# A change to a kernel

A Trainium2 kernel in raw Bass. Each change is traced through the code before it is run; then its result is given, and at the end why.

## The inputs

From the reference program:

~~~python
D_MODEL = 2048
BATCH = 1
SEQ = 256
DEPTH = 1
CHUNK = 64
Q_BLOCK = 128
N_MIXERS = 3
RMS_EPS = 1e-6
SB_HEADS = 16
SB_HEAD_DIM = D_MODEL // SB_HEADS
HG_HEADS = 16
HG_KEY_DIM = D_MODEL // HG_HEADS
HG_VAL_DIM = D_MODEL // HG_HEADS
HG_WIDTH = HG_HEADS * HG_KEY_DIM
MLA_HEADS = 16
MLA_NOPE = 128
MLA_ROPE = 64
MLA_V = 128
MLA_Q_RANK = 768
MLA_KV_RANK = 512
ROPE_THETA = 10000.0
D_FF = 4 * D_MODEL
LEFT_CHUNKS = 8
BAND = LEFT_CHUNKS + 1
MIX_WIDTH = D_MODEL
ATTN_WIDTH = MIX_WIDTH // 2
POOL_WIDTH = MIX_WIDTH - ATTN_WIDTH
HEAD_DIM = 128
N_HEADS = ATTN_WIDTH // HEAD_DIM
REL_CLIP = 128
POOL_WINDOWS = (2, 4, 8, 16)
N_POOL_GROUPS = len(POOL_WINDOWS)
POOL_GROUP = POOL_WIDTH // N_POOL_GROUPS
IN_WIDTH = 3 * ATTN_WIDTH + POOL_WIDTH
D_FF_2 = 5632
CONV_WIDTH = 3
NORM_EPS = 1e-6
_drawn_inputs = setup_inputs
def setup_inputs(seed=0):
    out = dict(first_inputs(seed))
    for name, value in second_inputs(seed + 1).items():
        if name != "x":
            out[name + "_2"] = value
    return out
def setup_inputs(seed=0):
    import zlib
    import numpy as np
    out = dict(_drawn_inputs(seed))
    spreads = {}
    factors = {'norm_mix': 3.372,
     'norm_mlp': 2.848,
     'pre_mix_g_2': 3.315,
     'rel_bias_2': 4.647,
     'pool_scale_2': 3.78,
     'post_mix_g_2': 3.456,
     'pre_ffn_g_2': 3.311,
     'conv_b_2': 6.974,
     'post_ffn_g_2': 4.804}
    for name, (base, spread) in spreads.items():
        noise = np.random.default_rng([zlib.crc32(name.encode()), seed]).standard_normal(out[name].shape)
        drawn = base * np.exp(spread * noise) if base else spread * noise
        out[name] = __import__('jax').numpy.asarray(drawn.astype(out[name].dtype))
    for name, factor in factors.items():
        out[name] = (out[name] * factor).astype(out[name].dtype)
    return out
~~~

## The kernel

This version passes the check below. Parts that the changes do not touch are left out, as marked.

~~~python
import concourse.bass as bass
from concourse import mybir
from contextlib import ExitStack
F32 = mybir.dt.float32
F32R = mybir.dt.float32r
ALU = mybir.AluOpType
ACT = mybir.ActivationFunctionType
MAX_X = mybir.AxisListType.X
KT = 16
TOK = 256
STRIP = 512
NRAW = 6
NW = 5
LEAD = NW - 1
HELD = 5
EPS = 1e-6
QSCALE = 128.0 ** -0.5
WINDOWS = (2, 4, 8, 16)
BLOCKS = ((0, 0), (0, 1), (1, 1))
SPANS = ((slice(0, 128), 0), (slice(128, 384), 4))
ALL8 = tuple(range(8))
QUARTERS = {"s0": 2, "s1": 2, "s2": 2, "s3": 1}
class Plan:
    def __init__(self, sem):
        self.sem, self.sems, self.count = sem, {}, {}
        self.steps, self.later_steps, self.at = [], {}, 0
        self.pieces = []
    def done(self, name, by=1):
        if name not in self.sems:
            self.sems[name], self.count[name] = self.sem(f"s_{name}"), 0
        self.count[name] += by
        return self.sems[name], self.count[name]
    def step(self, kind, **kw):
        self.steps.append(dict(kind=kind, **kw))
        return self.steps[-1]
    def after(self, i, job, ahead=False):
        jobs = self.later_steps.setdefault(i, [])
        jobs.insert(0 if ahead else len(jobs), job)
    def later(self, n, job):
        i, left = self.at, 4 * n
        while left > 0:
            i += 1
            left -= QUARTERS.get(self.pieces[i]["kind"], 4) if i < len(self.pieces) else 4
        self.after(i, job)
def plan_program(sem):
    p = Plan(sem)
    step, done, after, later = p.step, p.done, p.after, p.later
    free = {n: [] for n in ("QK1", "T0", "T1", "E", "zs", "set0", "set1", "set2", "mT", "qk0", "qk1", "v0", "v1", "A0", "A1", "sums")}
    st = {}
    now = [0]
    taken = []
    def side_set():
        assert not taken
        return 2
    ident0, tri0, ones0 = done("const_set"), done("const_set"), done("const_set")
    ident, tri = done("const_cut"), done("const_cut")
    step("consts", set=(ident0, tri0, ones0), cut=(ident, tri))
    tx = [done(f"x{c}", 16) for c in range(8)]
    gain = done("gains", 16)
    step("load_gains", done=gain)
    step("load_x", c=0, done=tx[0])
    step("warm_up", ones=ones0)
    step("ready_sqrt", need=ones0)
    tri_r, ones_r = done("const_round"), done("const_round")
    step("round_consts", tri=tri, ones=ones0, done=(tri_r, ones_r))
    tile_hl = [None] * KT
    strips, set_of = [0], {}
    def first_tiles(a, b):
        for j in range(a, b):
            hi, lo = done("tile_hi"), done("tile_lo")
            step("gain_tile", j=j, gain="mix", need=[tx[j // 2], gain], hi=hi, lo=lo)
            tile_hl[j] = lo
    def strip(w, col, ks, mov, tiles, evac, koff=0):
        first = len(p.pieces)
        strips[0] += 1
        for n, kp in enumerate(ks):
            src = (w, "rows", kp * 256, col)
            p.pieces.append(dict(src=src, shape=2, mov=mov, kt=2 * (kp - koff), tiles=tiles, kind="N", first=n == 0,
                                 start=(n == 0, n == 0), last=n == len(ks) - 1, evac=evac, early=None, strip=strips[0]))
        return first
    def strip_pair(w, s4, ks, tail, mov, tiles, evacs, koff=0, sevens=(), fold=None):
        plain = [kp for kp in ks if kp not in sevens]
        first, n = len(p.pieces), len(plain) - tail
        for i in range(2):
            strip(w, (s4 + i) * STRIP, plain, mov, tiles, evacs[i], koff)
        a, b = p.pieces[first:first + len(plain)], p.pieces[first + len(plain):]
        if not sevens:
            p.pieces[first:] = a[:n] + b[:n] + a[n:] + b[n:]
            return first
        b[0]["first"], b[0]["start"] = False, (False, True)
        lead, gap = (4, 3) if tail else (2, 3 if len(plain) > 7 else 2)
        rest = a[lead:n] + b[:n] if tail else a[lead:n - 1] + b[:2] + a[n - 1:] + b[2:]
        p.pieces[first:] = a[:lead]
        for m, kp in enumerate(sevens):
            seven(w, s4, kp, mov, tiles, (a[0]["strip"], b[0]["strip"]), koff, m, m == 0, fold if m == len(sevens) - 1 else None)
            p.pieces += rest[gap * m:gap * m + gap] if m < len(sevens) - 1 else rest[gap * m:]
        p.pieces += a[n:] + b[n:] if tail else []
        order = [q["strip"] if q["kind"] == "N" else 0 for q in p.pieces[first:]]
        assert max(j for j, k in enumerate(order) if k == 0) < max(j for j, k in enumerate(order) if k == a[0]["strip"])
        assert min(j for j, k in enumerate(order) if k == 0) < min(j for j, k in enumerate(order) if k == b[0]["strip"])
        return first
    def seven(w, s4, kp, mov, tiles, pair, koff, m, opens, fold):
        for i, kind in enumerate(("s0", "s1", "s2", "s3")):
            src = (w, "rows", kp * 256, (s4 + i) * STRIP) if i < 2 else None
            p.pieces.append(dict(src=src, shape=2, mov=mov, kt=2 * (kp - koff), tiles=tiles, kind=kind, m=m, first=False,
                                 opens=opens, last=False, evac=None, early=None, strip=None, pair=pair,
                                 fold=fold if i == 3 else None, closes=fold is not None))
    def squares(n, buf, need, odd="T1"):
        name = odd if n % 2 else "E"
        sq, half = done("sq_squared"), done("sq_halved")
        quart = done("sq_quartered") if n else None
        total = done("sq_total")
        step("squares", n=n, src=buf, buf=name, need=need, free=list(free[name]), zs_free=list(free["zs"]),
             sq=sq, half=half, quart=quart, total=total, before=st.get("total") if n else None)
        free[name] = [total]
        st["total"] = total
    def rms(name, col):
        s = side_set()
        total, mean, root = done("rms_total"), done("rms_mean"), done("rms_root")
        rec, sq, prod = done("rms_rec"), done("rms_rec"), done("rms_rec")
        r, scaled = done("rms_r"), done("rms_r")
        step("rms", set=s, col=col, need=st["total"], free=list(free[f"set{s}"]), ones=ones0,
             total=total, mean=mean, root=root, rec=rec, sq=sq, prod=prod, r=r, scaled=scaled)
        free["zs"], free[f"set{s}"] = [total], [mean]
        st[name + "c"] = scaled
    mixed_tokens = {}
    def mix_tokens(mov, src, k, n, need):
        d = [done("token_mixed") for c in range(4)]
        hi, lo = done("mixed_hi"), done("mixed_lo")
        step("mix_tokens", mov=mov, src=src, k=k, n=n, need=[*need, *free["sums"]], d=d, hi=hi)
        free["sums"] = [lo]
        later(1, lambda: step("mix_low", mov=mov, k=k, n=n, hi=hi, lo=lo))
        for j in range(k, k + n):
            mixed_tokens[mov, j] = lo
        return d[3]
    def fold_into(to, s4, fresh=False):
        def f(sets, k):
            copied = done("fold_copied")
            marks = [done("folded") for i in range(5 if fresh else 8)]
            step("fold", to=to, s4=s4, k=k, sums_free=list(free["sums"]), copied=copied, marks=marks, fresh=fresh)
            def second():
                step("fold_rest", to=to, s4=s4, marks=marks, fresh=fresh)
                free["sums"], free["set2"] = [marks[-1]], [marks[-1]]
                st["fold", s4], st["fold", s4 + 1] = marks[-1], marks[-1]
                taken.clear()
            later(1, second)
        return f
    def row_squares(n, need, gained=False):
        sq = [done("row_squared") for t in range(2)]
        step("row_squares", n=n, need=need, gained=gained, t0_free=list(free["T0"]), done=sq)
        free["T0"], st["rows_sq"] = [sq[1]], sq[1]
        return sq
    def row_norm(into):
        total, mean, root = done("row_total"), done("rms_mean"), done("rms_root")
        rec, sq, prod, r = done("rms_rec"), done("rms_rec"), done("rms_rec"), done("rms_r")
        step("row_norm", need=st["rows_sq"], total=total, mean=mean, root=root, rec=rec, sq=sq, prod=prod, r=r)
        st[into] = r
    def row_pair():
        total, mean = done("row_total", 2), done("rms_mean", 2)
        first = dict(root=done("rms_root"), rec=done("rms_rec"), sq=done("rms_rec"), prod=done("rms_rec"), r=done("rms_r"))
        square, moved, mean2 = done("rms_moved"), done("rms_moved"), done("rms_mean")
        second = dict(root=done("rms_root"), rec=done("rms_rec"), sq=done("rms_rec"), prod=done("rms_rec"), r=done("rms_r"))
        both, scaled = done("rms_r"), done("rms_r")
        step("row_pair", need=st["rows_sq"], total=total, mean=mean, first=first,
             square=square, moved=moved, mean2=mean2, second=second, both=both, scaled=scaled)
        st["r3c"], st["r4c"] = first["r"], scaled
    def turn(n, gain_name, need):
        s = side_set()
        turned = [done("rows_turned") for i in range(3)]
        hi = [done("tile_hi") for j in range(4)]
        lo = [done("tile_lo") for j in range(4)]
        step("turn", n=n, set=s, gain=gain_name, tiles=(0, 1, 2, 3), need=[*need, ident, *free[f"set{s}"]], added=None,
             turned=turned, hi=hi, lo=lo)
        free[f"set{s}"] = [lo[3]]
        tile_hl[4 * n:4 * n + 4] = lo
# ... lines 176 to 254 left out
    def sb_scores(g):
        def f():
# ... lines 257 to 263 left out
            def halves():
                hi, lo = done("sb_hi"), done("sb_lo")
                step("sb_halves", g=g, need=[cut, *free[f"A{g % 2}"]], hi=hi, lo=lo)
# ... lines 267 to 270 left out
    def sb_weights(g):
        def f():
# ... lines 273 to 277 left out
            st["A", g] = cut
        return f
    oHL_tiles = [None] * KT
    def values(g, blk):
        def f():
            s = side_set()
            mm, hi, lo = done("val_mm"), done("val_hi"), done("val_lo")
            step("values", g=g, blk=blk, set=s, need=[st["v", g], st["A", g], *free[f"set{s}"]], mm=mm, hi=hi, lo=lo)
            free[f"v{g % 2}"], free[f"A{g % 2}"] = [mm], [mm]
# ... lines 287 to 360 left out
        loaded, cut = done("bias", 16), done("bias_cut")
# ... lines 362 to 370 left out
    for c, n in enumerate((6, 5, 5)):
# ... lines 372 to 375 left out
        for s4 in (0, 2):
            evacs = [evac_rows(s4 + m, "pre2" if c == 2 else None, load_bias if c == 2 and s4 + m == 3 else None)
                     for m in range(2)]
            i = strip_pair("mlp_w2", s4, tuple(range(2 * at, 2 * (at + n))), 0 if s4 else 2, "hid1", hid_tiles, evacs, koff=2 * at,
# ... lines 380 to 466 left out
    def sm_turn(g):
        def f():
            turned = done("probs_turned")
            step("sm_turn", g=g, need=[st["sp", g], *free[f"A{g % 2}"]], done=turned)
            free["zs"], st["A", g] = [turned], turned
# ... lines 472 to 539 left out
    def evac_conv(j, which, t0, last, at_first):
        n = next_trip()
        def f(s, k):
# ... lines 543 to 562 left out
            def gated(c):
# ... lines 564 to 568 left out
                step("gate", need=[c, st["gelu"]], done=g)
# ... lines 570 to 763 left out
def build(nc, A, out):
    with ExitStack() as ctx:
        def sb(name, shape, dt=F32):
            return ctx.enter_context(nc.sbuf_tensor(name, shape, dt))
# ... lines 768 to 786 left out
        ps = [ctx.enter_context(nc.psum_tensor(f"ps{i}", [128, n, 512], F32)) for i, n in enumerate((2, 2, 4))]
        def area(*specs):
            with ExitStack() as phase:
                return [phase.enter_context(nc.sbuf_tensor(n, sh, dt)) for n, sh, dt in specs]
        E_lo, = area(("E_lo", [128, 1536], F32R))
        E = sb("E", [128, 1536])
        def attention_area(n):
            return area((f"A{n}", [128, 2, 4, 384], F32), (f"vb{n}", [128, 4096 // 2], F32),
# ... lines 795 to 806 left out
        wsum = sb("wsum", [128, 3, STRIP])
        halves = wsum[:, :, :].rearrange("p j n -> p (j n)")
# ... lines 809 to 844 left out
        p = plan_program(lambda name: ctx.enter_context(nc.semaphore(name)))
# ... lines 846 to 869 left out
        def source(q):
            w, how, at, col = q["src"]
            if how == "rows":
                return A[w][0][at:at + 256, col:col + STRIP].rearrange("(t p) n -> p t n", p=128)
            return A[w][0][at:at + 2].rearrange("g (t p) n -> p (g t) n", p=128)
        def sync_program(e):
            made = {}
            sent = 0
            for st in p.steps:
                k = st["kind"]
                if k == "load_x":
                    c = st["c"]
                    e.dma_start(x_chunk(c), A["x"][c]).then_inc(st["done"][0], 16)
                elif k == "load_rows":
                    t, cs = st["c"] // 4, slice(st["c"] % 4 * STRIP, (st["c"] % 4 + 1) * STRIP)
                    e.dma_start(xN[:, t, cs], A["x_rows"][t * 128:(t + 1) * 128, cs]).then_inc(st["done"][0], 16)
# ... lines 886 to 914 left out
                elif k == "load_half":
                    i, t = st["i"], st["t"]
                    w, _, at, col = pieces[i]["src"]
                    e.dma_start(rawv[:, i, t * STRIP:(t + 1) * STRIP],
                                A[w][0][at + 128 * t:at + 128 * (t + 1), col:col + STRIP]).then_inc(st["done"][0], 16)
                elif k == "load_conv":
                    e.dma_start(conv[:, :, :].rearrange("p j n -> p (j n)"), A["conv"]).then_inc(st["done"][0], 16)
# ... lines 922 to 936 left out
        def scalar_program(e):
# ... lines 938 to 942 left out
            for st in p.steps:
                k = st["kind"]
                if k == "load_gains":
                    e.dma_start(gains[:, 0:72], A["gains"]).then_inc(st["done"][0], 16)
                elif k == "fold":
# ... lines 948 to 950 left out
                    e.activation(wsum[:, 0, :], ps[2][:, 3, :], ACT.Copy).then_inc(st["copied"][0], 1)
# ... lines 952 to 1006 left out
                elif k == "row_of_gains":
                    name, dst = {"final": ("final_norm", final_row), "mixed": ("post_mix_g_2", mixed_row[:, :]),
                                 "last": ("post_ffn_g_2", g_row[:, :])}[st["name"]]
                    src = bass.AP(tensor=A[name].tensor, offset=0, ap=[[0, 128], [1, 2048]])
# ... lines 1011 to 1080 left out
                elif k == "load_bias":
                    e.wait_ge(*st["need"])
                    e.dma_start(vb2[:, :], A["rel_band"]).then_inc(st["loaded"][0], 16)
# ... lines 1084 to 1155 left out
        def vector_program(e):
# ... lines 1157 to 1171 left out
            for st in p.steps:
# ... lines 1173 to 1195 left out
                elif k == "weight_sums":
# ... lines 1197 to 1200 left out
                    e.tensor_tensor(wsum[:, 0, :], a[:, 0, :], b[:, 0, :], ALU.add).then_inc(made[1][0], 1)
                    e.tensor_tensor(b[:, 0, :], b[:, 0, :], b[:, 1, :], ALU.add).then_inc(made[3][0], 1)
                    e.wait_ge(*made[1])
                    e.tensor_tensor(wsum[:, 1, :], wsum[:, 0, :], b[:, 1, :], ALU.add).then_inc(made[2][0], 1)
                    e.wait_ge(*made[2])
                    e.tensor_tensor(wsum[:, 2, :], wsum[:, 1, :], a[:, 1, :], ALU.add).then_inc(made[4][0], 1)
# ... lines 1207 to 1223 left out
                elif k in ("fold", "fold_rest"):
# ... lines 1225 to 1227 left out
                    if k == "fold":
                        e.wait_ge(*st["copied"])
                        e.tensor_tensor(wsum[:, 0, :], P[:, 0, :], wsum[:, 0, :], ALU.add).then_inc(m[0][0], 1)
                        if st["fresh"]:
                            e.tensor_copy(x[:, 0, a], P[:, 0, :]).then_inc(m[1][0], 1)
                            e.wait_ge(*m[0])
                            e.tensor_tensor(x[:, 1, a], P[:, 2, :], wsum[:, 0, :], ALU.add).then_inc(m[2][0], 1)
                        else:
                            e.tensor_tensor(x[:, 0, a], x[:, 0, a], P[:, 0, :], ALU.add).then_inc(m[1][0], 1)
                            e.wait_ge(*m[0])
                            e.tensor_tensor(wsum[:, 1, :], P[:, 2, :], wsum[:, 0, :], ALU.add).then_inc(m[2][0], 1)
                            e.tensor_tensor(wsum[:, 2, :], P[:, 1, :], wsum[:, 0, :], ALU.subtract).then_inc(m[3][0], 1)
                    elif st["fresh"]:
                        e.tensor_tensor(x[:, 0, b], P[:, 1, :], wsum[:, 0, :], ALU.subtract).then_inc(m[3][0], 1)
                        e.wait_ge(*m[2])
                        e.tensor_tensor(x[:, 1, b], P[:, 1, :], x[:, 1, a], ALU.subtract).then_inc(m[4][0], 1)
                    else:
                        e.wait_ge(*m[3])
                        e.tensor_tensor(wsum[:, 0, :], P[:, 1, :], wsum[:, 1, :], ALU.subtract).then_inc(m[4][0], 1)
                        e.tensor_tensor(x[:, 1, a], x[:, 1, a], wsum[:, 1, :], ALU.add).then_inc(m[5][0], 1)
                        e.tensor_tensor(x[:, 0, b], x[:, 0, b], wsum[:, 2, :], ALU.add).then_inc(m[6][0], 1)
                        e.wait_ge(*m[4])
                        e.tensor_tensor(x[:, 1, b], x[:, 1, b], wsum[:, 0, :], ALU.add).then_inc(m[7][0], 1)
# ... lines 1251 to 1367 left out
                elif k == "means":
# ... lines 1369 to 1371 left out
                    for j in range(2):
                        g = 2 * st["u"] + j
                        tiles, B = slice(2 * j, 2 * j + 2), bufs[g % 2]
                        tail, head, less = st["m"][j]
                        e.scalar_tensor_tensor(out=B[:, tiles, 16:TOK], in0=B[:, tiles, 16:TOK], scalar=1.0 / WINDOWS[g],
                                               in1=E4[:, tiles, 16:TOK], op0=ALU.mult, op1=ALU.subtract).then_inc(tail[0], 1)
# ... lines 1378 to 1380 left out
                        e.wait_ge(*tail)
# ... lines 1382 to 1440 left out
                    mean, r, y, h = moments(slice(0, 2))
                    e.wait_ge(*st["sq"][1])
                    e.wait_ge(*st["part"])
                    e.scalar_tensor_tensor(out=mean, in0=row_sums[:, :, 3], scalar=1.0 / 2048, in1=rs[:, 22:24], op0=ALU.mult,
                                           op1=ALU.add).then_inc(st["mean"][0], 1)
                    newton(st, cols["a"], slice(0, 2), st["sq2"])
                elif k == "conv_older":
                    C = E4 if st["which"] else Z4
                    n0 = st["which"] * 44 + 4 * st["j"]
                    for d, marks in ((1, st["d1"]), (2, st["d2"])):
                        for a in range(2):
                            m = st["m0"] + a
                            e.wait_ge(*(st["c"][m] if d == 1 else st["d1"][a]))
                            e.scalar_tensor_tensor(out=C[:, m, d:TOK], in0=T1[:, m, 0:TOK - d],
                                                   scalar=conv[:, 2 - d, n0 + m:n0 + m + 1], in1=C[:, m, d:TOK], op0=ALU.mult,
                                                   op1=ALU.add).then_inc(marks[a][0], 1)
                elif k == "gate":
                    for t in st["need"]:
                        e.wait_ge(*t)
                    e.tensor_tensor(E4, E4, Z4, ALU.mult).then_inc(st["done"][0], 1)
                elif k == "gate_low":
                    t0 = st["t0"]
                    e.wait_ge(*st["hi"])
                    e.tensor_tensor(hid2[:, t0:t0 + 4, TOK:2 * TOK], E4, hid2[:, t0:t0 + 4, 0:TOK].bitcast(F32),
                                    ALU.subtract).then_inc(st["lo"][0], 1)
                elif k == "y_first":
                    if st["folded"]:
                        e.wait_ge(*st["folded"])
                    for t in range(2):
                        e.wait_ge(*st["mm"][t])
                        cs = slice(st["s4"] * STRIP, (st["s4"] + 1) * STRIP)
                        if st["folded"]:
                            e.tensor_tensor(xn[:, t, cs], xn[:, t, cs], ps[st["set"]][:, t, :], ALU.add).then_inc(st["done"][t][0], 1)
                        else:
                            e.tensor_copy(xn[:, t, cs], ps[st["set"]][:, t, :]).then_inc(st["done"][t][0], 1)
                elif k in ("y_sum", "y_last"):
                    t, s4 = st["t"], st["s4"]
                    cs = slice(s4 * STRIP, (s4 + 1) * STRIP)
                    half = slice(t, t + 1)
                    total = rs[:, 22 + t:23 + t]
                    if k == "y_last":
                        e.wait_ge(*st["squared"])
                        e.tensor_reduce(total, row_sums[:, t, 0:3], MAX_X, ALU.add).then_inc(st["total"][0], 1)
                        e.wait_ge(*st["total"])
                        e.tensor_scalar(total, total, 1.0 / 2048, EPS, ALU.mult, ALU.add).then_inc(st["part"][0], 1)
                    e.wait_ge(*st["mm"])
                    e.tensor_tensor(xn[:, t, cs], xn[:, t, cs], ps[st["set"]][:, t, :], ALU.add).then_inc(st["y"][0], 1)
                    if k == "y_last":
                        mean, r, y, h = moments(half)
                        e.wait_ge(*st["y"])
                        e.wait_ge(*st["g_row"])
                        e.wait_ge(*st["staged"])
                        e.tensor_tensor(stage[:, t, cs], xn[:, t, cs], g_row[:, cs], ALU.mult).then_inc(st["g"][0], 1)
                        e.wait_ge(*st["q"])
                        e.wait_ge(*st["part"])
                        e.scalar_tensor_tensor(out=mean, in0=row_sums[:, t, 3:4], scalar=1.0 / 2048, in1=total, op0=ALU.mult,
                                               op1=ALU.add).then_inc(st["mean"][0], 1)
                        e.wait_ge(*st["mean"])
                        e.tensor_scalar(total, mean, -0.5, None, ALU.mult).then_inc(st["prod"][0], 1)
                        e.wait_ge(*st["root"])
                        e.reciprocal(y, r).then_inc(st["rec"][0], 1)
                        e.wait_ge(*st["rec"])
                        e.wait_ge(st["prod"][0], st["prod"][1] - 1)
                        e.scalar_tensor_tensor(out=h, in0=y, scalar=total, in1=y, op0=ALU.mult, op1=ALU.mult).then_inc(st["prod"][0], 1)
                        e.wait_ge(*st["prod"])
                        e.scalar_tensor_tensor(out=cols["a"][:, half], in0=h, scalar=1.5, in1=y, op0=ALU.add,
                                               op1=ALU.mult).then_inc(st["r"][0], 1)
                        e.wait_ge(*st["r"])
                        for b, gained, _, made in st["parts"]:
                            if b != 1:
                                bs = slice(b * 512, (b + 1) * 512)
                                e.wait_ge(*gained)
                                y_gained = (stage if b == s4 else xn)[:, t, bs]
                                e.scalar_tensor_tensor(out=stage[:, t, bs], in0=y_gained, scalar=cols["a"][:, half],
                                                       in1=xN[:, t, bs], op0=ALU.mult, op1=ALU.add).then_inc(made[0], 1)
        def pool_program(e):
            def keep_past(buf, done):
                for b in (0, 2):
                    v = buf[:, b * 512:(b + 1) * 512].rearrange("p (h q) -> p h q", h=4)
                    e.affine_select(out=v, in_=v, compare_op=ALU.is_gt, fill=0.0, base=0, pattern=[[0, 4], [1, 128]],
                                    channel_multiplier=-1).then_inc(done[0], 1)
            for st in p.steps:
                k = st["kind"]
                if k == "consts":
                    e.memset(ident[:, :], 0.0).then_inc(st["set"][0][0], 1)
                    e.memset(tri[:, :], 1.0).then_inc(st["set"][1][0], 1)
                    e.memset(ones[:, :], 1.0).then_inc(st["set"][2][0], 1)
                    e.wait_ge(*st["set"][0])
                    e.affine_select(out=ident[:, :], in_=ident[:, :], compare_op=ALU.not_equal, fill=1.0, base=0,
                                    pattern=[[-1, 128]], channel_multiplier=1).then_inc(st["cut"][0][0], 1)
                    e.wait_ge(*st["set"][1])
                    e.affine_select(out=tri[:, :], in_=tri[:, :], compare_op=ALU.is_ge, fill=0.0, base=0,
                                    pattern=[[-1, 128]], channel_multiplier=1).then_inc(st["cut"][1][0], 1)
                elif k == "squares":
                    B = square_buf[st["buf"]]
                    e.wait_ge(*st["sq"])
                    e.tensor_tensor(B[:, 0:2, :], B[:, 0:2, :], B[:, 2:4, :], ALU.add).then_inc(st["half"][0], 1)
                    e.wait_ge(*st["half"])
                    if st["n"] == 0:
                        for t in st["zs_free"]:
                            e.wait_ge(*t)
                        e.tensor_tensor(Z4[:, 0, :], B[:, 0, :], B[:, 1, :], ALU.add).then_inc(st["total"][0], 1)
                    else:
                        e.tensor_tensor(B[:, 0, :], B[:, 0, :], B[:, 1, :], ALU.add).then_inc(st["quart"][0], 1)
                        e.wait_ge(*st["quart"])
                        e.wait_ge(*st["before"])
                        e.tensor_tensor(Z4[:, 0, :], Z4[:, 0, :], B[:, 0, :], ALU.add).then_inc(st["total"][0], 1)
                elif k == "sb_scores":
                    e.wait_ge(*st["soft"])
                    keep_past(E, st["cut"])
                elif k == "sb_weights":
                    e.wait_ge(*st["ex"])
                    keep_past(A1[:, st["g"] % 2, :, :].rearrange("p h n -> p (h n)"), st["cut"])
                elif k == "windows":
                    e.wait_ge(*st["turned"])
                    for t in st["w_free"]:
                        e.wait_ge(*t)
                    src = E4
                    for i, (added, copied) in enumerate(st["rounds"]):
                        sh = 1 << i
                        a = 2 if i == 2 * st["u"] + 1 else 0
                        dst = (W1, W0)[i % 2]
                        e.tensor_tensor(dst[:, a:4, sh:TOK], src[:, a:4, sh:TOK], src[:, a:4, 0:TOK - sh],
                                        ALU.add).then_inc(added[0], 1)
                        e.tensor_copy(dst[:, a:4, 0:sh], src[:, a:4, 0:sh]).then_inc(copied[0], 1)
                        e.wait_ge(*added)
                        e.wait_ge(*copied)
                        src = dst
                elif k == "y_sum":
                    t, cs = st["t"], slice(st["s4"] * STRIP, (st["s4"] + 1) * STRIP)
                    e.wait_ge(*st["q"])
                    e.wait_ge(*st["g_row"])
                    e.tensor_tensor(xn[:, t, cs], xn[:, t, cs], g_row[:, cs], ALU.mult).then_inc(st["g"][0], 1)
                elif k == "y_last":
                    t = st["t"]
                    for b, _, scaled, made in st["parts"]:
                        if b == 1 and t == 0:
                            cs = slice(b * 512, (b + 1) * 512)
                            e.wait_ge(*scaled)
                            e.tensor_tensor(stage[:, t, cs], stage[:, t, cs], xN[:, t, cs], ALU.add).then_inc(made[0], 1)
        def tensor_program(e):
            def mm(o, l, r, start, stop):
                return e.matmul(o, l, r, start=start, stop=stop, skip_group_check=True)
            def tp(o, i):
                return e.transpose(o, i, ident[:, :])
            def row_products(q, row, P):
                wh, wl, mov, kt = Wh[:, q["n"] % NW, :], Wl[:, q["n"] % NW, :], movs[q["mov"]], q["kt"]
                for t in range(2):
                    c = slice(t * 512, (t + 1) * 512)
                    hi = mov[:, kt + t, row * 128:(row + 1) * 128]
                    lo = mov[:, kt + t, TOK + row * 128:TOK + (row + 1) * 128]
                    mm(P[:, row, :], hi, wh[:, c], q["start"][row] and t == 0, False)
                    mm(P[:, row, :], hi, wl[:, c], False, False)
                    m = mm(P[:, row, :], lo, wh[:, c], False, q["last"] and t == 1)
                return m
            def seven_products(q):
                wh, wl = Wh[:, q["n"] % NW, :], Wl[:, q["n"] % NW, :]
                even, odd, mix = movs[q["mov"]][:, q["kt"], :], movs[q["mov"]][:, q["kt"] + 1, :], mixes[q["mov"]][:, q["m"], :, :]
                a, b, side = ps[q["set"][0]], ps[q["set"][1]], ps[2]
                halves_of = {"a11": (even, 0, TOK), "a12": (odd, 0, TOK), "a22": (odd, 128, TOK + 128),
                             **{f"d{c}": (mix[:, c, :], 0, 128) for c in range(4)}}
                terms = {"s0": (("a11", side[:, 0, :], q["opens"], True), ("a12", a[:, 0, :], False, False)),
                         "s1": (("d1", side[:, 2, :], q["opens"], True), ("d3", b[:, 0, :], q["opens"], False)),
                         "s2": (("d0", side[:, 1, :], q["opens"], True), ("d2", side[:, 3, :], q["opens"], True)),
                         "s3": (("a22", a[:, 1, :], False, False),)}[q["kind"]]
                for t, (name, P, starts, ends) in enumerate(terms):
# ... lines 1607 to 1662 left out
            for st in p.steps:
# ... lines 1664 to 1674 left out
                    if q["early"]:
                        early_products(q, P).then_inc(p.mm, 1)
                    elif st["half"]:
                        half_products(q, P, (st["half"], st["lo"])).then_inc(p.mm, 1)
                    elif q["kind"] == "P":
                        group_products(q, P).then_inc(p.mm, 1)
                    else:
                        for row in st["rows"]:
                            m = row_products(q, row, P)
                            if row == 0 and st["row0"]:
                                m.then_inc(p.row0, 1)
                            if row == 1:
                                m.then_inc(p.mm, 1)
                elif k == "warm_up":
                    e.wait_ge(*st["ones"])
                    for n in range(10):
                        mm(ps[2][:, 3, 0:128], ones[:, :], ones[:, :], True, True)
                elif k == "rms":
                    P = ps[st["set"]]
                    e.wait_ge(*st["need"])
                    e.wait_ge(*st["ones"])
                    for t in st["free"]:
                        e.wait_ge(*t)
                    for t in range(2):
                        m = mm(P[:, 0, t:t + 1], Z4[:, 0, t * 128:(t + 1) * 128], ones[:, 0:1], True, True)
                    m.then_inc(st["total"][0], 1)
                elif k == "y_last" and st["t"] == 1:
                    for b, gained, scaled, _ in st["parts"]:
                        if b == 1:
                            cs = slice(b * 512, (b + 1) * 512)
                            for t in st["side_free"]:
                                e.wait_ge(*t)
                            mm(ps[st["side"]][:, 0, :], ident[:, :], xN[:, 1, cs], True, False)
                            e.wait_ge(*scaled)
                            e.wait_ge(*gained)
                            mm(ps[st["side"]][:, 0, :], diag, xn[:, 1, cs], False, True).then_inc(st["summed_out"][0], 1)
                elif k == "turn":
                    turn_tiles(st)
                elif k == "sb_scores":
                    g, P = st["g"], ps[st["set"]]
                    q, kk = qk[:, g % 2, 0, :, :], qk[:, g % 2, 1, :, :]
                    for t in st["need"]:
                        e.wait_ge(*t)
                    for h in range(4):
                        for b, (i, j) in enumerate(BLOCKS):
                            m = mm(P[:, b, h * 128:(h + 1) * 128], kk[:, h, i * 128:(i + 1) * 128],
                                   q[:, h, j * 128:(j + 1) * 128], True, True)
                    m.then_inc(st["mm"][0], 1)
                elif k == "sb_weights":
                    g, P = st["g"], ps[st["set"]]
                    for t in st["need"]:
                        e.wait_ge(*t)
                    for b, terms in enumerate((((tri_r, 0),), ((tri_r, 1), (ones_r, 2)), ((tri_r, 2),))):
                        for n, (l, at) in enumerate(terms):
                            c = slice(at * 512, (at + 1) * 512)
                            mm(P[:, b, :], l[:, :], E_hi[:, g % 2, c], n == 0, False)
                            m = mm(P[:, b, :], l[:, :], E_lo[:, c], False, n == len(terms) - 1)
                    m.then_inc(st["mm"][0], 1)
                elif k == "values":
                    g, blk, P = st["g"], st["blk"], ps[st["set"]]
                    v = vbv[blk]
                    for t in st["need"]:
                        e.wait_ge(*t)
                    for h in range(4):
                        c = slice(h * 128, (h + 1) * 128)
                        mm(P[:, h, 0:256], v[:, g % 2, 0, c], attention_weights(g, blk, h, 0, 2), True, False)
                        m = mm(P[:, h, 128:256], v[:, g % 2, 1, c], attention_weights(g, blk, h, 2, 1), False, True)
                    m.then_inc(st["mm"][0], 1)
                elif k == "sm_scores":
                    g, P = st["g"], ps[st["set"]]
                    q, kk = qk[:, g % 2, 0, :, :], qk[:, g % 2, 1, :, :]
                    for t in st["need"]:
                        e.wait_ge(*t)
                    for h in range(4):
                        mm(P[:, h, 0:128], q[:, h, 0:128], kk[:, h, 0:128], True, True)
                        m = mm(P[:, h, 128:384], q[:, h, 128:256], kk[:, h, :], True, True)
                    m.then_inc(st["mm"][0], 1)
                elif k == "mixed_norm":
                    for t in st["free"]:
                        e.wait_ge(*t)
                    for n in range(14):
                        m = mm(ps[st["set"]][:, 3, 0:128], ones[:, :], ones[:, :], True, True)
                    m.then_inc(st["warm"][0], 1)
        p.out = ctx.enter_context(nc.semaphore("s_out"))
        p.warm = ctx.enter_context(nc.semaphore("s_table_ready"))
        block = ctx.enter_context(nc.Block())
        @block.sync
        def _(eng):
            sync_program(eng)
        @block.scalar
        def _(eng):
            scalar_program(eng)
        @block.vector
        def _(eng):
            vector_program(eng)
        @block.gpsimd
        def _(eng):
            pool_program(eng)
        @block.tensor
        def _(eng):
            tensor_program(eng)
_INS = ["sb_w_qkv", "sb_w_o", "mlp_w1", "mlp_w2", "w_in_2", "pool_w_2", "w_o_2", "w_up_2", "w_down_2", "final_norm", "post_mix_g_2",
       "post_ffn_g_2"]
_MOVED = {"mlp_w1": slice(0, 4), "norm_mlp": slice(0, 4), "w_in_2": slice(0, 3), "pre_mix_g_2": slice(0, 3),
          "w_up_2": slice(3, 4), "pre_ffn_g_2": slice(3, 4)}
_GAINS = ["norm_mix", "norm_mlp", "pre_mix_g_2", "pre_ffn_g_2", "pool_scale_2"]
def kernel(**inputs):
    import numpy as _np
    import concourse.bacc as _bacc
    from concourse import mybir as _mybir
    from concourse.bass_utils import run_bass_kernel_spmd as _run
    nc = _bacc.Bacc("TRN2", target_bir_lowering=False, num_devices=1, dynamic_dma_scratch_size=1024)
    arrays = {n: _np.ascontiguousarray(inputs[n]) for n in _INS}
    arrays["x"] = _np.ascontiguousarray(_np.reshape(inputs["x"][0].T, (8, 2, 128, 256)).transpose(0, 2, 1, 3)).reshape(8, 128, 512)
    arrays["x_rows"] = _np.ascontiguousarray(inputs["x"][0])
    def moved(name):
        a = _np.reshape(inputs[name], (4, 4, 4, 32, -1)).copy()
        strips = _MOVED[name]
        a[strips] = a[strips].transpose(0, 2, 1, 3, 4)
        return a
    for n in ("mlp_w1", "w_in_2", "w_up_2"):
        arrays[n] = moved(n).reshape(arrays[n].shape)
    for n, a, b in (("sb_w_qkv", 0, 4096), ("mlp_w1", 0, 8192), ("w_in_2", 0, 2048), ("w_in_2", 3072, 4096), ("w_up_2", 0, 11264)):
        w = arrays[n].copy()
        blocks = _np.reshape(w[..., a:b], (1, 2048, -1, 4, 4, 32)).swapaxes(3, 4)
        w[..., a:b] = blocks.reshape(1, 2048, b - a)
        arrays[n] = w
    arrays["gains"] = _np.ascontiguousarray(_np.concatenate([_np.reshape(moved(n) if n in _MOVED else inputs[n],
                                                                         (-1, 128)) for n in _GAINS]).T)
    taps = _np.concatenate([_np.reshape(inputs[n], (-1, 128)) for n in ("conv_w_2", "conv_b_2")])
    arrays["conv"] = _np.ascontiguousarray(taps.T)
    rows = _np.asarray(inputs["rel_bias_2"])[0, :, ::-1]
    rows = _np.concatenate([_np.repeat(rows[:, :1], 128, axis=1), rows], axis=1)
    arrays["rel_band"] = _np.ascontiguousarray(_np.stack([rows[:, 128 - p:384 - p].reshape(-1) for p in range(128)]))
    feed, args = {}, {}
    for name, a in arrays.items():
        feed[f"in_{name}_dram"] = a
        args[name] = nc.dram_tensor(f"in_{name}_dram", a.shape, _mybir.dt.from_np(a.dtype), kind="ExternalInput").ap()
    out = nc.dram_tensor("out_0_dram", (1, 256, 2048), F32, kind="ExternalOutput").ap()
    build(nc, args, out)
    r = _run(nc, [feed], core_ids=[0])
    return r.results[0]["out_0_dram"]
~~~

## The check

Each version is built for the chip and then run in the instruction-level simulator with its race detector on. The run must end, and the outputs must be finite and agree with the reference within bounds. A version can fail by a data race, a semaphore race, a deadlock, NaN or inf, wrong values, a read of memory that it has not written, or a refusal by the build. The simulator fills memory that was never written with NaN and refuses most reads of bytes that still belong to an earlier tile.

## Change 1, to the kernel above

~~~diff
--- before.py
+++ after.py
@@ -1521,6 +1521,9 @@
                                     channel_multiplier=-1).then_inc(done[0], 1)
             for st in p.steps:
                 k = st["kind"]
+                if k == "gate":
+                    e.dma_start(wsum[:, 0, :], A["mlp_w2"][0][0:128, 0:512], accum_op=ALU.add).then_inc(p.acc, 16)
+                    p.nacc = 16
                 if k == "consts":
                     e.memset(ident[:, :], 0.0).then_inc(st["set"][0][0], 1)
                     e.memset(tri[:, :], 1.0).then_inc(st["set"][1][0], 1)
@@ -1755,6 +1758,7 @@
                     for n in range(14):
                         m = mm(ps[st["set"]][:, 3, 0:128], ones[:, :], ones[:, :], True, True)
                     m.then_inc(st["warm"][0], 1)
+        p.acc = ctx.enter_context(nc.semaphore("s_acc"))
         p.out = ctx.enter_context(nc.semaphore("s_out"))
         p.warm = ctx.enter_context(nc.semaphore("s_table_ready"))
         block = ctx.enter_context(nc.Block())
~~~

### Trace

1. The diff, in order.
 - Hunk 1, `pool_program`: on every step of kind `gate`, a DMA issued from GpSimd, `e.dma_start(wsum[:, 0, :], A["mlp_w2"][0][0:128, 0:512], accum_op=ALU.add).then_inc(p.acc, 16)`, then `p.nacc = 16`. It touches `wsum` row 0 (128 partitions × 512 F32), DRAM `mlp_w2`, semaphore `p.acc`.
 - Hunk 2, `build`: `p.acc = ctx.enter_context(nc.semaphore("s_acc"))`, one more semaphore.

2. Is the name live when used? `p.acc` is assigned before `block = ctx.enter_context(nc.Block())`, and `pool_program` runs from `@block.gpsimd` after it. `Plan` has no `__slots__`. Closed.

3. Is the DMA legal? Accumulation in a DMA needs the software path from GpSimd, which the Trainium skill states in its DMA page, and the issuer is `e` of `@block.gpsimd`. Source rows `A["mlp_w2"][0][0:128, 0:512]` have shape 128×512 inside a weight of 8192×2048; destination `wsum[:, 0, :]` is 128×512, since `wsum = sb("wsum", [128, 3, STRIP])` with STRIP 512. The increment is 16. The source dtype is that of the input, float32 by the way the same weight feeds `rawv`. `dynamic_dma_scratch_size=1024` leaves a small descriptor area; 128 rows of 2 KiB give about 128 descriptor pairs plus completions. Whether 1024 covers that is not on the printed lines; stays open as a minor risk of refusal.

4. How many times does it run? The step is appended in `gated(c)` inside `evac_conv`, `step("gate", need=[c, st["gelu"]], done=g)`. `d_ff_2` is 5632 = 44 tiles of 128, and `gate_low` works on 4 tiles at a time (`hid2[:, t0:t0 + 4, ...]`), so 11 gate steps. First trip raises `p.acc` to 16, second to 32, a middle (sixth) to 96, the last to 176. `p.nacc = 16` is a Python attribute that no printed line reads.

5. Which waits precede the DMA on Pool? None in the new branch: no `e.wait_ge` stands before `dma_start`. The Pool branches for `gate` hold nothing else, so Pool reaches the first one once its previous kind is issued. The preceding Pool work by step order is `squares`, with `e.wait_ge(*st["half"])` and similar, before the up-projection. After the first, ten further `gate` DMAs follow. So several accumulates can go out back to back.

6. Do those DMAs conflict among themselves? Each reads and writes `wsum[:, 0, :]`. The Trainium skill's DMA page states that two DMAs through one engine are unordered without a completion wait, and that an accumulate's read and later write hold nothing in between. No `wait_ge` names `p.acc`. Trips 1 and 2 thus read-modify-write the same 2 KiB per partition with no order: a conflict by itself.

7. Who else uses `wsum` row 0 at that time? Vector `weight_sums` writes it: `e.tensor_tensor(wsum[:, 0, :], a[:, 0, :], b[:, 0, :], ALU.add)`, then reads it for `wsum[:, 1, :]`. Scalar `fold` writes it: `e.activation(wsum[:, 0, :], ps[2][:, 3, :], ACT.Copy)`, and Vector `fold` adds into it. `halves = wsum[...]` gives another view. The `y_first` branch with `st["folded"]` shows folds also serving the `w_down_2` strips after the gates. Is any of these held behind the accumulate? Their waits name `copied`, `m[...]`, `made[...]`, `sums_free`; none names `s_acc`. So a later `weight_sums` or `fold` write races with a DMA still landing.

8. Could the earlier writers be ordered before the first DMA at least? Pool's waits are on squares semaphores, which follow from `xn` or norm work rather than from every `wsum` reader; whatever they cover, the later side in step 7 stays open, as does step 6.

9. Other failure kinds. Is `wsum` written before the first accumulate? Earlier MLP strips call `weight_sums` and `fold`, so row 0 holds data in the program's order; a never-written read is unlikely. Values: a late landing between `wsum[:, 0, :]` being written and read would spoil a fold, but only if it lands there, and the detector reports the unordered pair first. Semaphore: no `wait_ge` names `s_acc`, so none can be met by mixed increments, and none can deadlock on it.

10. Weighing. The unordered accumulates onto `wsum[:, 0, :]`, against each other across eleven gates and against Vector and Scalar uses, are present on any schedule of the race detector's ordering. A refusal over descriptor scratch is possible but unsupported; wrong values come behind. The forecast is a data race on `wsum` row 0.

Verdict before the run: it fails with a data race (chance of passing: 3 in 100).

### Result

The version failed with a data race.

~~~text
RaceCondition: Single-core race (core 0)
READ(wsum) without proper synchronization with prior op WRITE(wsum) that updates s_acc to 16, but this READ only waited on s_acc >= 0. Both are SDMA packets (numbered per (queue, engine) ring, over the whole run, in the order their producers registered them): prior is packets on SWDGE queue 0 (qPoolDynamic) engines 0,1,2,3,4,5,6,7,8,9,10,11,12,13,14,15 (#0 on engine 0); current is packets on SWDGE queue 0 (qPoolDynamic) engines 0,1,2,3,4,5,6,7,8,9,10,11,12,13,14,15 (#1 on engine 0): same ring (engine 0), but no packet from #0 up to (not including) #1 carries DMB, and a bit on the later packet  [cut]
Prior Instruction I-8917 :  PL DMACopy wait:S[s_win_copied]>=6 out=[dt.float32@wsum_set:[[1536, 128], [1, 512]]] in=[dt.float32@in_mlp_w2_dram_set:[[2048, 128], [1, 512]]] queue=qPoolDynamic mode=Copy oob_is_err=True cce_op=AluOpType.add single_packet=False ant_dge_precooked=False  update:S[s_acc]+=16
Current Instruction I-8918 :  PL DMACopy out=[dt.float32@wsum_set:[[1536, 128], [1, 512]]] in=[dt.float32@in_mlp_w2_dram_set:[[2048, 128], [1, 512]]] queue=qPoolDynamic mode=Copy oob_is_err=True cce_op=AluOpType.add single_packet=False ant_dge_precooked=False  update:S[s_acc]+=16
~~~

## Why change 1 failed

Another version passed the same check. Against the failing version:

~~~diff
--- before.py
+++ after.py
@@ -90,6 +90,8 @@
         b[0]["first"], b[0]["start"] = False, (False, True)
         lead, gap = (4, 3) if tail else (2, 3 if len(plain) > 7 else 2)
         rest = a[lead:n] + b[:n] if tail else a[lead:n - 1] + b[:2] + a[n - 1:] + b[2:]
+        if tail and len(plain) == 7:
+            lead, rest = 3, [*b[:3], a[3], b[3], a[4], b[4]]
         p.pieces[first:] = a[:lead]
         for m, kp in enumerate(sevens):
             seven(w, s4, kp, mov, tiles, (a[0]["strip"], b[0]["strip"]), koff, m, m == 0, fold if m == len(sevens) - 1 else None)
@@ -1521,9 +1523,6 @@
                                     channel_multiplier=-1).then_inc(done[0], 1)
             for st in p.steps:
                 k = st["kind"]
-                if k == "gate":
-                    e.dma_start(wsum[:, 0, :], A["mlp_w2"][0][0:128, 0:512], accum_op=ALU.add).then_inc(p.acc, 16)
-                    p.nacc = 16
                 if k == "consts":
                     e.memset(ident[:, :], 0.0).then_inc(st["set"][0][0], 1)
                     e.memset(tri[:, :], 1.0).then_inc(st["set"][1][0], 1)
@@ -1758,7 +1757,6 @@
                     for n in range(14):
                         m = mm(ps[st["set"]][:, 3, 0:128], ones[:, :], ones[:, :], True, True)
                     m.then_inc(st["warm"][0], 1)
-        p.acc = ctx.enter_context(nc.semaphore("s_acc"))
         p.out = ctx.enter_context(nc.semaphore("s_out"))
         p.warm = ctx.enter_context(nc.semaphore("s_table_ready"))
         block = ctx.enter_context(nc.Block())
~~~

Each `gate` step issues `e.dma_start(wsum[:, 0, :], ..., accum_op=ALU.add).then_inc(p.acc, 16)` from GpSimd. No `wait_ge` on `p.acc` stands anywhere, and the printed Pool program has no other branch for `gate`.

The message names two such copies in succession, I-8917 and I-8918, on the same SWDGE queue. Both address `wsum` row 0, 128 partitions by 512 F32. The first carries `wait:S[s_win_copied]>=6`, the trailing `e.wait_ge(*copied)` of `windows`; the second carries no wait. An accumulate reads its destination, so I-8918 reads bytes that I-8917 writes while having waited only on `s_acc >= 0`. Sharing a ring does not order them: the message says no packet from #0 up to, not including, #1 carries a DMB.

The message reports the missing wait; the deciding rule is on the Trainium skill's DMA page: two DMAs through one engine are unordered without the completion semaphore, and an accumulate can lose a write that lands in between.

Hunk 2 of the repair removes the DMA and hunk 3 its now unused semaphore. Hunk 1 only reorders weight pieces in `strip_pair` and touches neither. Removing the DMA cures the fault, because no accumulating DMA is left.

A chip could be harmed too: by that page additions to `wsum` can be lost. How far that reaches the output was not run.

The trace in hindsight. The forecast was right. Step 6 decided it: successive accumulates on `wsum[:, 0, :]` with no wait on `p.acc`.

Step 5 is false in "The preceding Pool work by step order is `squares`": I-8917 waits on `s_win_copied`, so it is `windows`. Step 8 repeats it in "Pool's waits are on squares semaphores".

The build succeeded, which settles the descriptor-scratch doubt of step 3.

Step 4's eleven gates rest on a left-out loop; 44 / 4 = 11 and 176 = 11 × 16 recount. Step 7's later clashes with `weight_sums` and `fold`, and step 9's claim that row 0 was already written, rest on left-out ordering; the message does not name them. The passing version has no such clash, since the DMA is gone.

To carry over. When a change adds an accumulating DMA inside a repeated step, check that each issue waits for the previous one's completion semaphore before touching the same bytes; sharing a queue does not order them.
